# Sample-side indexer of the sparse-attention layer: block-diagonal query and weight operands, merged page-parity groups, moved buffers and new semaphore totals

A Trainium2 kernel in raw Bass, reviewed for correctness before it was run.

## The reference

~~~python
import math
import jax
import jax.numpy as jnp
from jax import lax
import numpy as np
D_MODEL = 1024
BATCH = 1
SEQ = 512
DEPTH = 2
DEC_BATCH = 8
DEC_SEQ = 8
PAST_LEN = 2048
PAGE_SIZE = 128
N_HEADS = 16
HEAD_DIM = D_MODEL // N_HEADS
KV_HEADS = 2
GROUP = N_HEADS // KV_HEADS
IDX_HEADS = 8
IDX_DIM = 64
TOPK_MAX = 256
WINDOW = 128
N_BUCKETS = 32
MAX_DISTANCE = 128
D_FF = 2688
RMS_EPS = 1e-6
Q_BLOCK = 128
N_A_LAYERS = (DEPTH + 1) // 2
N_B_LAYERS = DEPTH // 2
QW = N_HEADS * HEAD_DIM
KVW = KV_HEADS * HEAD_DIM
A_SPLITS = (QW, QW + KVW, QW + 2 * KVW, QW + 2 * KVW + IDX_HEADS * IDX_DIM,
            QW + 2 * KVW + IDX_HEADS * IDX_DIM + IDX_DIM)
A_IN = A_SPLITS[-1] + IDX_HEADS
B_SPLITS = (QW, QW + KVW)
B_IN = QW + 2 * KVW
NEG = float(np.finfo(np.float32).min)
kernel_name = 'hybrid_dsa_swa_macaron_step'
def rmsnorm(x, g):
    xf = x.astype(jnp.float32)
    y = xf * lax.rsqrt(jnp.mean(xf * xf, axis=-1, keepdims=True) + RMS_EPS)
    return (y * g.astype(jnp.float32)).astype(x.dtype)
def swiglu(h, w_gate, w_up, w_down):
    return (jax.nn.silu(h @ w_gate) * (h @ w_up)) @ w_down
def t5_bucket(dist):
    n = jnp.maximum(dist, 0)
    max_exact = N_BUCKETS // 2
    nf = jnp.maximum(n, 1).astype(jnp.float32)
    log_part = jnp.log(nf / max_exact) / math.log(MAX_DISTANCE / max_exact) * (N_BUCKETS - max_exact)
    large = jnp.minimum(max_exact + log_part.astype(jnp.int32), N_BUCKETS - 1)
    return jnp.where(n < max_exact, n, large)
def rel_bias(dist, table):
    return table[t5_bucket(dist)].astype(jnp.float32)
def sink_softmax(logits, sinks):
    s = sinks.astype(jnp.float32).reshape(KV_HEADS, GROUP, 1, 1)
    m = jnp.maximum(jnp.max(logits, axis=-1, keepdims=True), s)
    e = jnp.exp(logits - m)
    return e / (jnp.sum(e, axis=-1, keepdims=True) + jnp.exp(s - m))
def split_a(h, w_in):
    lead = h.shape[:-1]
    q, k, v, qi, ki, wi = jnp.split(h @ w_in, A_SPLITS, axis=-1)
    return (q.reshape(*lead, KV_HEADS, GROUP, HEAD_DIM), k.reshape(*lead, KV_HEADS, HEAD_DIM),
            v.reshape(*lead, KV_HEADS, HEAD_DIM), qi.reshape(*lead, IDX_HEADS, IDX_DIM), ki, wi)
def split_b(h, w_in):
    lead = h.shape[:-1]
    q, k, v = jnp.split(h @ w_in, B_SPLITS, axis=-1)
    return (q.reshape(*lead, KV_HEADS, GROUP, HEAD_DIM), k.reshape(*lead, KV_HEADS, HEAD_DIM),
            v.reshape(*lead, KV_HEADS, HEAD_DIM))
def indexer_scores(qi, wi, ki):
    dots = jnp.einsum('bthd,bsd->bths', qi, ki).astype(jnp.float32) * IDX_DIM ** -0.5
    return jnp.einsum('bths,bth->bts', jax.nn.relu(dots), wi.astype(jnp.float32) * IDX_HEADS ** -0.5)
def sparse_attend(q, k_sel, v_sel, dist, table):
    bias = rel_bias(dist, table)
    bias = jnp.moveaxis(bias.reshape(*bias.shape[:-1], KV_HEADS, GROUP), -3, -1)
    logits = jnp.einsum('btngd,btjnd->btngj', q, k_sel).astype(jnp.float32) * HEAD_DIM ** -0.5 + bias
    logits = jnp.where((dist >= 0)[:, :, None, None, :], logits, NEG)
    p = jax.nn.softmax(logits, axis=-1).astype(v_sel.dtype)
    o = jnp.einsum('btngj,btjnd->btngd', p, v_sel)
    return o.reshape(*o.shape[:2], QW)
def dsa_prompt(h, w_in, w_out, table):
    b, t, _ = h.shape
    q, k, v, qi, ki, wi = split_a(h, w_in)
    topk = min(TOPK_MAX, t // 4)
    n_blk = t // Q_BLOCK
    key_pos = jnp.arange(t, dtype=jnp.int32)
    bidx = jnp.arange(b)[:, None, None]
    def to_blocks(a):
        return jnp.moveaxis(a.reshape(b, n_blk, Q_BLOCK, *a.shape[2:]), 1, 0)
    def block(args):
        qb, qib, wib, qpos = args
        scores = indexer_scores(qib, wib, ki)
        scores = jnp.where(key_pos[None, None, :] <= qpos[None, :, None], scores, NEG)
        _, sel = lax.top_k(scores, topk)
        dist = qpos[None, :, None] - sel
        return sparse_attend(qb, k[bidx, sel], v[bidx, sel], dist, table)
    out = lax.map(block, (to_blocks(q), to_blocks(qi), to_blocks(wi), key_pos.reshape(n_blk, Q_BLOCK)))
    out = jnp.moveaxis(out, 0, 1).reshape(b, t, QW)
    return out @ w_out, jnp.stack([k, v], axis=2), ki
def dsa_sample(h, cache_kv, cache_idx, layer, page_table, w_in, w_out, table):
    b, tn, _ = h.shape
    past = page_table.shape[1] * PAGE_SIZE
    topk = min(TOPK_MAX, (past + tn) // 4)
    q, k, v, qi, ki, wi = split_a(h, w_in)
    kv_new = jnp.stack([k, v], axis=2)
    ki_all = jnp.concatenate([cache_idx[layer, page_table].reshape(b, past, IDX_DIM), ki], axis=1)
    qpos = past + jnp.arange(tn, dtype=jnp.int32)
    key_pos = jnp.arange(past + tn, dtype=jnp.int32)
    scores = indexer_scores(qi, wi, ki_all)
    scores = jnp.where(key_pos[None, None, :] <= qpos[None, :, None], scores, NEG)
    _, sel = lax.top_k(scores, topk)
    bidx = jnp.arange(b)[:, None, None]
    sel_past = jnp.minimum(sel, past - 1)
    phys = page_table[bidx, sel_past // PAGE_SIZE]
    kv_past = cache_kv[layer, phys, sel_past % PAGE_SIZE]
    kv_cur = kv_new[bidx, jnp.clip(sel - past, 0, tn - 1)]
    kv_sel = jnp.where((sel < past)[..., None, None, None], kv_past, kv_cur)
    dist = qpos[None, :, None] - sel
    out = sparse_attend(q, kv_sel[..., 0, :, :], kv_sel[..., 1, :, :], dist, table)
    return out @ w_out, kv_new, ki
def swa_prompt(h, w_in, w_out, sinks, table):
    b, t, _ = h.shape
    n_blk = t // WINDOW
    q, k, v = split_b(h, w_in)
    qb = q.reshape(b, n_blk, WINDOW, KV_HEADS, GROUP, HEAD_DIM)
    def band(a):
        ab = a.reshape(b, n_blk, WINDOW, KV_HEADS, HEAD_DIM)
        prev = jnp.concatenate([jnp.zeros_like(ab[:, :1]), ab[:, :-1]], axis=1)
        return jnp.concatenate([prev, ab], axis=2)
    kb, vb = band(k), band(v)
    qloc = jnp.arange(WINDOW, dtype=jnp.int32)[:, None] + WINDOW
    kloc = jnp.arange(2 * WINDOW, dtype=jnp.int32)[None, :]
    dist = qloc - kloc
    valid = (dist >= 0) & (dist <= WINDOW)
    first = (jnp.arange(n_blk) == 0)[:, None, None]
    valid = valid[None] & ~(first & (kloc < WINDOW)[None])
    bias = jnp.transpose(rel_bias(dist, table).reshape(WINDOW, 2 * WINDOW, KV_HEADS, GROUP), (2, 3, 0, 1))
    logits = jnp.einsum('bcqngd,bcknd->bcngqk', qb, kb).astype(jnp.float32) * HEAD_DIM ** -0.5 + bias
    logits = jnp.where(valid[None, :, None, None], logits, NEG)
    p = sink_softmax(logits, sinks).astype(vb.dtype)
    o = jnp.einsum('bcngqk,bcknd->bcqngd', p, vb).reshape(b, t, QW)
    kv = jnp.stack([k, v], axis=2)
    return o @ w_out, kv[:, t - WINDOW:]
def swa_sample(h, state, past, w_in, w_out, sinks, table):
    b, tn, _ = h.shape
    q, k, v = split_b(h, w_in)
    kv_all = jnp.concatenate([state, jnp.stack([k, v], axis=2)], axis=1)
    qpos = past + jnp.arange(tn, dtype=jnp.int32)
    kpos = past - WINDOW + jnp.arange(WINDOW + tn, dtype=jnp.int32)
    dist = qpos[:, None] - kpos[None, :]
    valid = (dist >= 0) & (dist <= WINDOW)
    bias = jnp.transpose(rel_bias(dist, table).reshape(tn, WINDOW + tn, KV_HEADS, GROUP), (2, 3, 0, 1))
    logits = jnp.einsum('bqngd,bknd->bngqk', q, kv_all[:, :, 0]).astype(jnp.float32) * HEAD_DIM ** -0.5 + bias
    logits = jnp.where(valid, logits, NEG)
    p = sink_softmax(logits, sinks).astype(kv_all.dtype)
    o = jnp.einsum('bngqk,bknd->bqngd', p, kv_all[:, :, 1]).reshape(b, tn, QW)
    return o @ w_out, kv_all[:, tn:]
def setup_inputs(seed: int = 0) -> dict:
    key = jax.random.key(seed)
    ks = jax.random.split(key, 18)
    n_pages = PAST_LEN // PAGE_SIZE
    n_pool = (5 * DEC_BATCH * n_pages) // 4
    def nrm(k, shape, scale=1.0):
        return jax.random.normal(k, shape, jnp.float32) * scale
    page_table = jax.random.permutation(ks[5], n_pool)[:DEC_BATCH * n_pages].reshape(DEC_BATCH, n_pages).astype(jnp.int32)
    return {
        'x_prompt': nrm(ks[0], (BATCH, SEQ, D_MODEL)),
        'x_sample': nrm(ks[1], (DEC_BATCH, DEC_SEQ, D_MODEL)),
        'cache_kv': nrm(ks[2], (N_A_LAYERS, n_pool, PAGE_SIZE, 2, KV_HEADS, HEAD_DIM)),
        'cache_idx': nrm(ks[3], (N_A_LAYERS, n_pool, PAGE_SIZE, IDX_DIM)),
        'state_win_kv': nrm(ks[4], (N_B_LAYERS, DEC_BATCH, WINDOW, 2, KV_HEADS, HEAD_DIM)),
        'page_table': page_table,
        'rel_bias': nrm(ks[6], (N_BUCKETS, N_HEADS), 0.5),
        'ffn_norm': 1.0 + nrm(ks[7], (DEPTH, 2, D_MODEL), 0.1),
        'ffn_w_gate': nrm(ks[8], (DEPTH, 2, D_MODEL, D_FF), D_MODEL ** -0.5),
        'ffn_w_up': nrm(ks[9], (DEPTH, 2, D_MODEL, D_FF), D_MODEL ** -0.5),
        'ffn_w_down': nrm(ks[10], (DEPTH, 2, D_FF, D_MODEL), D_FF ** -0.5),
        'mix_norm': 1.0 + nrm(ks[11], (DEPTH, D_MODEL), 0.1),
        'a_w_in': nrm(ks[12], (N_A_LAYERS, D_MODEL, A_IN), D_MODEL ** -0.5),
        'a_w_out': nrm(ks[13], (N_A_LAYERS, QW, D_MODEL), QW ** -0.5),
        'b_w_in': nrm(ks[14], (N_B_LAYERS, D_MODEL, B_IN), D_MODEL ** -0.5),
        'b_w_out': nrm(ks[15], (N_B_LAYERS, QW, D_MODEL), QW ** -0.5),
        'b_sinks': nrm(ks[16], (N_B_LAYERS, N_HEADS)),
        'final_norm': 1.0 + nrm(ks[17], (D_MODEL,), 0.1),
    }
def reference(x_prompt, x_sample, cache_kv, cache_idx, state_win_kv, page_table, rel_bias, ffn_norm,
              ffn_w_gate, ffn_w_up, ffn_w_down, mix_norm, a_w_in, a_w_out, b_w_in, b_w_out, b_sinks, final_norm):
    past = page_table.shape[1] * PAGE_SIZE
    xp, xs = x_prompt, x_sample
    kv_p, idx_p, win_p, kv_s, idx_s, win_s = [], [], [], [], [], []
    for i in range(DEPTH):
        xp = xp + 0.5 * swiglu(rmsnorm(xp, ffn_norm[i, 0]), ffn_w_gate[i, 0], ffn_w_up[i, 0], ffn_w_down[i, 0])
        xs = xs + 0.5 * swiglu(rmsnorm(xs, ffn_norm[i, 0]), ffn_w_gate[i, 0], ffn_w_up[i, 0], ffn_w_down[i, 0])
        hp = rmsnorm(xp, mix_norm[i])
        hs = rmsnorm(xs, mix_norm[i])
        j = i // 2
        if i % 2 == 0:
            yp, kvp, kip = dsa_prompt(hp, a_w_in[j], a_w_out[j], rel_bias)
            ys, kvs, kis = dsa_sample(hs, cache_kv, cache_idx, j, page_table, a_w_in[j], a_w_out[j], rel_bias)
            kv_p.append(kvp)
            idx_p.append(kip)
            kv_s.append(kvs)
            idx_s.append(kis)
        else:
            yp, wp = swa_prompt(hp, b_w_in[j], b_w_out[j], b_sinks[j], rel_bias)
            ys, ws = swa_sample(hs, state_win_kv[j], past, b_w_in[j], b_w_out[j], b_sinks[j], rel_bias)
            win_p.append(wp)
            win_s.append(ws)
        xp = xp + yp
        xs = xs + ys
        xp = xp + 0.5 * swiglu(rmsnorm(xp, ffn_norm[i, 1]), ffn_w_gate[i, 1], ffn_w_up[i, 1], ffn_w_down[i, 1])
        xs = xs + 0.5 * swiglu(rmsnorm(xs, ffn_norm[i, 1]), ffn_w_gate[i, 1], ffn_w_up[i, 1], ffn_w_down[i, 1])
    y_prompt = rmsnorm(xp, final_norm)
    y_sample = rmsnorm(xs, final_norm)
    return (y_prompt, y_sample, jnp.stack(kv_p), jnp.stack(idx_p), jnp.stack(win_p),
            jnp.stack(kv_s), jnp.stack(idx_s), jnp.stack(win_s))
_drawn_inputs = setup_inputs
def setup_inputs(seed=0):
    import zlib
    import numpy as np
    out = dict(_drawn_inputs(seed))
    spreads = {}
    factors = {'b_sinks': 5.248}
    for name, (base, spread) in spreads.items():
        noise = np.random.default_rng([zlib.crc32(name.encode()), seed]).standard_normal(out[name].shape)
        drawn = base * np.exp(spread * noise) if base else spread * noise
        out[name] = jnp.asarray(drawn.astype(out[name].dtype))
    for name, factor in factors.items():
        out[name] = (out[name] * factor).astype(out[name].dtype)
    return out
~~~

## The kernel before

This version passed the check below.

Parts that the change does not touch are left out, as marked.

~~~python
import math
from contextlib import ExitStack
import concourse.bass as bass
import numpy as np
from concourse import mybir
F32 = mybir.dt.float32
F32R = mybir.dt.float32r
BF16 = mybir.dt.bfloat16
ALU = mybir.AluOpType
ACT = mybir.ActivationFunctionType
AX = mybir.AxisListType.X
P = 128
D = 1024
ND = D // P
SEQ = 512
NQT = SEQ // P
NB, NT = 8, 8
NS = NB * NT
TOK = SEQ + NS
HALF = TOK // 2
NTT = -(-TOK // P)
FF = 2688
NF = FF // P
HEADS, HD, KVH = 16, 64, 2
GRP = HEADS // KVH
IH, IDIM = 8, 64
PAST, PAGE = 2048, 128
NPG = PAST // PAGE
NPOOL = 5 * NB * NPG // 4
KEYS = PAST + NT
NEAR = P + NT
TOPK_P = min(256, SEQ // 4)
TOPK_S = min(256, KEYS // 4)
QW, KVW = HEADS * HD, KVH * HD
A_IN = QW + 2 * KVW + IH * IDIM + IDIM + IH
EPS = 1e-6
MASK = -1.0e30
TAKEN = -3.0e38
NBUCK, MAXD = 32, 128
GW = 3 * P
SKEW = HEADS * GW
RING = 3
DB = NF // RING
GU_CHUNKS, DN_CHUNKS = 2 * NF, ND * RING
A_CHUNKS, B_CHUNKS = 1 + IH // 2 + 2 + GRP, 2 + GRP
# ... lines 46 to 54 left out
class Steps:
# ... lines 56 to 60 left out
    def settle(self):
        self.eng.wait_ge(self.sem, self.n if self.i is None else self.i * self.per + self.n)
    def done(self, ins):
        self.mark(ins)
        self.settle()
# ... lines 66 to 70 left out
def mixer_memory(sb, L):
# ... lines 72 to 74 left out
    with ExitStack() as c:
# ... lines 76 to 85 left out
        mb(c, "rsS", [P, NB])
        mb(c, "riS", [P, NB])
        mb(c, "esS", [P, NB])
        mb(c, "nsinkS", [P, 1])
        mb(c, "mx8", [P, 8])
        mb(c, "mx8p", [P, 8])
        if L == "A":
            with ExitStack() as c2:
                mb(c2, "pmask", [P, NQT - 1, SEQ], BF16)
                mb(c2, "scs", [NS, KEYS])
                mb(c2, "kiw", [P, NTT, IDIM + IH])
                mb(c2, "wis", [P, NQT, IH])
                mb(c2, "wbl", [P, NB // 2, NS])
                mb(c2, "pairm", [P, NB // 2, NS])
                mb(c2, "cmask", [P, P])
                mb(c2, "rep", [P, P])
                mb(c2, "tailm", [NS, NT])
            with ExitStack() as c2:
                mb(c2, "kv2", [P, NPG, 2 * KVW])
            mb(c, "kv2room", [P, NPG * 2 * KVW])
            with ExitStack() as c2:
                mb(c2, "kic", [P, NB, NPG // 2, PAGE])
            with ExitStack() as c2:
                mb(c2, "kv0", [P, NPG, 2 * KVW])
                mb(c2, "kv1", [P, NPG, 2 * KVW])
            with ExitStack() as c2:
                mb(c2, "scp", [P, NQT - 1, SEQ])
                mb(c2, "scp_pad", [P, NPG * 2 * KVW - (NQT - 1) * SEQ])
                mb(c2, "p", [P, 2, KVH, SEQ])
                mb(c2, "pt", [P, KVH, NQT, P])
                mb(c2, "otok", [P, GRP, KVH, HD])
            mb(c, "kvroom", [P, 2 * NPG * 2 * KVW])
            mb(c, "maskS", [NS, KEYS], BF16)
            mb(c, "selb", [NS, NB, P], BF16)
            mb(c, "qbd", [P, NB, P])
            with ExitStack() as c2:
                mb(c2, "kist", [P, 2, NPG, IDIM])
            with ExitStack() as c2:
                mb(c2, "qT", [P, GRP, TOK])
                with ExitStack() as c3:
                    mb(c3, "strip", [P, KVH, GRP, 2 * P])
                with ExitStack() as c3:
                    mb(c3, "vT", [P, TOK])
                    mb(c3, "kiT", [P, TOK])
                    mb(c3, "qiT", [P, IH // 2, TOK])
                    mb(c3, "qiS", [P, NB, IH, NT])
                    mb(c3, "r", [P, 2, SEQ])
            with ExitStack() as c2:
                mb(c2, "KT", [P, 2, PAST])
                mb(c2, "ps", [P, KEYS])
                mb(c2, "pts", [P, NPG + 1, P])
                mb(c2, "os", [P, P])
        else:
            mb(c, "kv", [P, NB, 2 * KVW])
            mb(c, "qbd", [P, NB, P])
            mb(c, "wm", [P, P])
            mb(c, "wmS", [P, NEAR])
            mb(c, "qT", [P, GRP, TOK])
# ... lines 144 to 154 left out
def bass_hybrid_step(nc, io):
    at = layout()
    ctx = ExitStack()
    with ctx:
        def sb(c, name, shape, dt=F32):
            return c.enter_context(nc.sbuf_tensor(name, shape, dt))
        def sem(name):
            return ctx.enter_context(nc.semaphore(name))
        X = sb(ctx, "X", [P, ND, TOK])
        XH = sb(ctx, "XH", [P, ND, TOK], F32R)
        XL = sb(ctx, "XL", [P, ND, TOK], F32R)
        WST = [sb(ctx, f"WST{s}", [P, ND * P]) for s in range(RING)]
        WSP = [sb(ctx, f"WSP{s}", [P, 2, ND * P], F32R) for s in range(RING)]
# ... lines 168 to 176 left out
        with ExitStack() as c:
            GH = sb(c, "GH", [P, NF, TOK], F32R)
            GL = sb(c, "GL", [P, NF, TOK], F32R)
# ... lines 180 to 188 left out
        psum = ctx.enter_context(nc.psum_tensor("psum", [P, 8, SEQ], F32))
        bank = [psum[:, k, :] for k in range(8)]
        PS = [psum[:, 2 * k:2 * k + 2, :] for k in range(4)]
        sample_logits = psum[:, 0:5, :].rearrange("p k c -> p (k c)")
        gscr = nc.dram_tensor("gscr", [P * (SKEW + 1)], F32, kind="Internal")
        kscr = nc.dram_tensor("kscr", [NB * NPG, PAGE * IDIM], F32, kind="Internal").ap()
# ... lines 195 to 209 left out
        MS = {L: {k: sem(k + L) for k in (
# ... lines 211 to 225 left out
        STAT = PS[3]
# ... lines 227 to 234 left out
        def _(sp):
            def chunk(n, i, per, parts):
                s = n % RING
                sp.wait_ge(w_split, n + 1 + per * i)
                for dst, src in parts(WST[s]):
                    sp.dma_start(dst, src).then_inc(stage_in[s], 16)
            def cols(w, c0, width=P):
                v = w.rearrange("(b p) n -> p b n", p=P)
# ... lines 243 to 345 left out
            for t in range(NTT):
                sp.wait_ge(fin_sb, t + 1)
                sp.wait_ge(fin_sbv, t + 1)
                dst = io["y_prompt"][0, t * P:(t + 1) * P, :] if t < NQT else \
                    io["y_sample"].rearrange("b t d -> (b t) d")
                sp.dma_start(dst, xtok[0:min(P, TOK - t * P), t, :]).then_inc(y_out, 16)
            sp.wait_ge(y_out, 16 * NTT)
        @block.gpsimd
# ... lines 354 to 394 left out
        def _(pe):
# ... lines 396 to 520 left out
            def paged_sample_attention(m, ms):
                ktg, ptg, ring = KT_TILES, PT_TILES, sample_order()
                LG = sample_logits
# ... lines 524 to 527 left out
                def bank_of(kind, b, k):
# ... lines 529 to 537 left out
                    return bank[5 + at_ % 2]
                def keys(b):
                    pe.wait_ge(ms[f"kv_in{b % KV_SLOTS}"], 16 * NPG * (b // KV_SLOTS + 1))
                    for k, pages in enumerate(ktg):
# ... lines 542 to 595 left out
            def window_sample_attention(m, ms):
# ... lines 597 to 612 left out
                for half in range(2):
                    for c in range(HALF_B):
                        b = half * HALF_B + c
                        pe.wait_ge(ms["psS_set"], b + 1)
                        at_ = slice(c * P, (c + 1) * P)
                        nc.tensor.transpose(bank[5 + half][:, at_], m["ps"][:, b, 0:P], ident[:, :])
                        ins = nc.tensor.transpose(bank[(7, 3)[half]][0:NT, at_], m["ps"][:, b, P:NEAR], ident[:, :])
                    ins.then_inc(ms["ptS_ps"], 1)
                for half in range(2):
                    pe.wait_ge(ms["ptS_evac"], half + 1)
                    pe.wait_ge(ms["ptnS_evac"], half + 1)
                    for c in range(HALF_B):
                        b = half * HALF_B + c
                        out = bank[(4, 0)[half]][:, c * P:(c + 1) * P]
                        mm(out, m["pts"][:, b, :], m["kv"][:, b, KVW:2 * KVW], start=True, stop=False)
                        ins = mm(out, m["ptsn"][:, b, :], m["vnew"][:, b, :], start=False, stop=True)
                    ins.then_inc(ms["pvS_ps"], 1)
                for half in range(2):
                    pe.wait_ge(ms["osS_set"], half + 1)
                    for c in range(HALF_B):
                        ins = nc.tensor.transpose(bank[1 + half][:, c * P:(c + 1) * P],
                                                  m["os"][:, half * HALF_B + c, :], ident[:, :])
                    ins.then_inc(ms["otS_ps"], 1)
                pe.wait_ge(ms["otS_evac"], 2)
            def indexer(m, ms, a0):
                u = 0
                pe.wait_ge(ms["qis_set"], 1)
                pe.wait_ge(ms["wbl_set"], 1)
                pe.wait_ge(ms["kic_set"], 2 * NB)
                pe.wait_ge(acc_evac, a0 + 3 + RING)
                groups = [(e, q) for q in range(2) for e in range(2)] + [None]
                todo = [(k, gr, j) for k, gr in enumerate(groups) for j in range(NB // 2)]
                def dots(u, k, gr, j):
                    if u > 1:
                        pe.wait_ge(ms["r_set"], u - 1)
                    else:
                        pe.wait_ge(ms["kic_set"], 2 * NB)
                    for bb in range(2):
                        b = 2 * j + bb
                        e = gr[0] if gr else 0
                        h = slice(e * IDIM, (e + 1) * IDIM)
                        w = SEQ if gr else NT
                        keys = m["kic"][h, b, 4 * gr[1]:4 * gr[1] + 4, :] if gr else \
                            m["kiT"][h, SEQ + b * NT:SEQ + (b + 1) * NT]
                        ins = mm(bank[6 + u % 2][bb * 64:(bb + 1) * 64, 0:w], m["qiS"][h, b, :, :], keys,
                                 start=True, stop=True)
                    ins.then_inc(ms["dots_ps"], 1)
                def weigh(u, k, gr, j):
                    w = SEQ if gr else NT
                    pe.wait_ge(ms["r_set"], u + 1)
                    if j == 0 and k > 1:
                        pe.wait_ge(ms["s_evac"], k - 1)
                    ins = mm(bank[4 + k % 2][0:NS, 0:w], m["wbl"][:, j, :], m["r"][:, u % 2, 0:w],
                             start=j == 0, stop=j == NB // 2 - 1)
                    ins.then_inc(ms["r_usedS"], 1)
                for u, (k, gr, j) in enumerate(todo):
                    dots(u, k, gr, j)
                    if u:
                        weigh(u - 1, *todo[u - 1])
                weigh(u, *todo[u])
                u = len(todo)
                for i in range(1, NQT):
                    for h in range(IH):
                        pe.wait_ge(ms["r_set"], u - 1)
                        s = slice(h % 2 * IDIM, (h % 2 + 1) * IDIM)
                        mm(bank[6 + u % 2][:, 0:(i + 1) * P], m["qiT"][s, h // 2, i * P:(i + 1) * P],
                           m["kiT"][s, 0:(i + 1) * P], start=True, stop=True).then_inc(ms["dots_ps"], 1)
                        u += 1
                pe.wait_ge(ms["r_set"], u)
            pe.wait_ge(const_in, 16 * N_CONST)
            pe.wait_ge(ones_set, 1)
            nc.tensor.transpose(bank[6][:, 0:7 * ND], grows[:, :], ident[0:7 * ND, 0:7 * ND]).then_inc(gain_ps, 1)
            mm(bank[7][0:HEADS, 0:GW], tabx[:, :], coef[:, :], start=True, stop=True).then_inc(g_ps, 1)
            pe.wait_ge(x_in, 16 * NTT)
            for d in range(ND):
# ... lines 688 to 699 left out
            pe.wait_ge(rstd_done, e)
            for c in range(1 + IH // 2):
                project(n0 + c, a0 + c, None, 0, IDIM + IH if c == 0 else P)
                if c:
                    for b in (2 * c - 2, 2 * c - 1):
                        pe.wait_ge(ms[f"kist_in{b % 2}"], 16 * (b // 2 + 1))
                        for h in range(2):
                            if b:
                                pe.wait_ge(ms["kic_set"], 2 * b - 1 + h)
                            for k in range(4):
                                ins = nc.tensor.transpose(
                                    bank[6 + h][:, k * P:(k + 1) * P],
                                    m["kist"][:, b % 2, 8 * h + 2 * k:8 * h + 2 * k + 2, :], ident[:, :])
                            ins.then_inc(ms["kict_ps"], 1)
            pe.wait_ge(ms["kic_set"], 2 * NB)
            for t in range(NTT):
                w = min(P, TOK - t * P)
                nc.tensor.transpose(bank[6][0:w, t * 72:t * 72 + IDIM], m["kiT"][0:IDIM, t * P:t * P + w],
                                    ident[0:IDIM, 0:IDIM])
                ins = nc.tensor.transpose(bank[6][0:w, t * 72 + IDIM:(t + 1) * 72],
                                          sq[IDIM:IDIM + IH, t * P:t * P + w], ident[IDIM:IDIM + IH, IDIM:IDIM + IH])
            ins.then_inc(ms["kiw_ps"], 1)
            pe.wait_ge(ms["mix_in"], 16 * N_MIX["A"])
            mm(bank[7][:, 0:NS], m["rep"][IDIM:IDIM + IH, :], sq[IDIM:IDIM + IH, SEQ:TOK], start=True, stop=True)\
                .then_inc(ms["rep_ps"], 1)
            pe.wait_ge(ms["kiw_sb"], 1)
            indexer(m, ms, a0)
            c = 1 + IH // 2
            pe.wait_ge(ms["s_evac"], 5)
            for c in range(c, c + 3):
                project(n0 + c, a0 + c, None, 0, P)
            mixer_new_rows(m, ms, a0 + c, 6)
            for c in range(c + 1, A_CHUNKS):
                project(n0 + c, a0 + c, None, 0, P)
            aend = a0 + A_CHUNKS
            prompt_attention("A", m, ms, aend)
            paged_sample_attention(m, ms)
            project_out("outA", aend)
            ffn("ffn1")
            ffn("ffn2")
            m, ms = mixers["B"], MS["B"]
# ... lines 741 to 770 left out
        def _(act):
# ... lines 772 to 843 left out
            def paged_sample_attention(m, ms):
                ring = sample_order()
                def keys(b):
                    for k, pages in enumerate(KT_TILES):
                        act.wait_ge(ms["ktS_ps"], b * KT_GROUPS + k + 1)
# ... lines 849 to 874 left out
            def window_sample_attention(m, ms):
# ... lines 876 to 886 left out
                for half in range(2):
                    act.wait_ge(ms["ptS_ps"], half + 1)
                    fn(m["ptsn"][:, half * HALF_B:(half + 1) * HALF_B, :].rearrange("p b k -> p (b k)"),
                       bank[(7, 3)[half]][0:NT, :], ACT.Copy).then_inc(ms["ptnS_evac"], 1)
            for dst, src in ((ident[:, :], io["c_ident"]), (grows[0:4 * ND, :], io["ffn_norm"].rearrange(
                    "l s (d p) -> (l s d) p", p=P)), (grows[4 * ND:6 * ND, :], io["mix_norm"].rearrange(
                    "l (d p) -> (l d) p", p=P)), (grows[6 * ND:7 * ND, :], io["final_norm"].rearrange(
                    "(d p) -> d p", p=P)), (tabx[0:NBUCK, :], io["rel_bias"]), (coef[:, :], io["c_coef"])):
                act.dma_start(dst, src).then_inc(const_in, 16)
            for t in range(NTT):
                src = io["x_prompt"][0, t * P:(t + 1) * P, :] if t < NQT else \
                    io["x_sample"].rearrange("b t d -> (b t) d")
                act.dma_start(xtok[0:src.shape[0], t, :], src).then_inc(x_in, 16)
            act.wait_ge(gain_ps, 1)
            fn(gains[:, :], bank[6][:, 0:7 * ND], ACT.Copy).then_inc(gain_set, 1)
            act.wait_ge(g_ps, 1)
            fn(gvec[:, :], bank[7][0:HEADS, 0:GW], ACT.Copy).then_inc(g_set, 1)
            act.wait_ge(g_set, 1)
            act.dma_start(bass.AP(tensor=gscr, offset=0, ap=[[GW, HEADS], [SKEW + 1, P], [1, GW]]),
                          gvec[:, :].unsqueeze(1).to_broadcast([HEADS, P, GW])).then_inc(g_out, 16)
            act.wait_ge(gain_set, 1)
            update(0)
            act.wait_ge(g_out, 16)
            ffn("ffn0")
            update(1)
            m, ms = mixers["A"], MS["A"]
            act.wait_ge(w_used, over("ffn0"))
            act.wait_ge(gh_ready, gh_base("ffn1"))
            for name, key in (("pairm", "c_pairm"), ("cmask", "c_cmask"), ("rep", "c_rep"), ("tailm", "c_tailm")):
                dst = m[name]
                dst = dst.rearrange("p a b -> p (a b)") if name == "pairm" else dst[:, :]
                act.dma_start(dst, io[key]).then_inc(ms["mix_in"], 16)
            root(1)
            for b in range(NB):
                for h in range(2):
                    act.wait_ge(ms["kict_ps"], 2 * b + h + 1)
                    fn(m["kic"][:, b, 4 * h:4 * h + 4, :].rearrange("p a b -> p (a b)"), bank[6 + h][:, :], ACT.Copy)\
                        .then_inc(ms["kic_set"], 1)
            act.wait_ge(ms["kiw_ps"], 1)
            kw = IDIM + IH
            fn(m["kiw"][:, 0:NQT, :].rearrange("p a b -> p (a b)"), bank[6][:, 0:NQT * kw], ACT.Copy)
            fn(m["kiw"][0:NS, NQT, :], bank[6][0:NS, NQT * kw:NTT * kw], ACT.Copy).then_inc(ms["kiw_sb"], 1)
            act.wait_ge(ms["kiw_sb"], 1)
            act.dma_start(io["new_idx_prompt"][0, 0].rearrange("(t p) d -> p t d", p=P),
                          m["kiw"][:, 0:NQT, 0:IDIM]).then_inc(kiw_out, 16)
            act.dma_start(io["new_idx_sample"][0].rearrange("b t d -> (b t) d"), m["kiw"][0:NS, NQT, 0:IDIM])\
                .then_inc(kiw_out, 16)
            nS = 5 * NB // 2
            for u in range(nS + (NQT - 1) * IH):
                act.wait_ge(ms["dots_ps"], u + 1)
                if 1 < u < nS + 2:
                    act.wait_ge(ms["r_usedS"], u - 1)
                elif u >= nS + 2:
                    act.wait_ge(ms["r_usedP"], u - nS - 1)
                w = (NT if u >= nS - NB // 2 else SEQ) if u < nS else ((u - nS) // IH + 2) * P
                fn(m["r"][:, u % 2, 0:w], bank[6 + u % 2][:, 0:w], ACT.Relu, scale=IDIM ** -0.5)\
                    .then_inc(ms["r_set"], 1)
            copy_rows(m, ms, "A")
            act.dma_start(io["new_kv_prompt"][0, 0].rearrange("(t p) s n d -> p t (s n d)", p=P),
                          m["kvtok"][:, 0:NQT, :]).then_inc(kv_out, 16)
            act.dma_start(io["new_kv_sample"][0].rearrange("b t s n d -> (b t) (s n d)"), m["kvtok"][0:NS, NQT, :])\
                .then_inc(kv_out, 16)
            act.wait_ge(ms["r_usedP"], (NQT - 1) * IH)
            act.wait_ge(ms["cm_used"], NQT - 1)
            act.wait_ge(kiw_out, 32)
            attention_loads(m, ms)
            prompt_attention("A", m, ms)
            paged_sample_attention(m, ms)
            act.wait_ge(kv_out, 32)
            update(2, deferred=True)
            ffn("ffn1")
            update(3)
# ... lines 959 to 967 left out
            sinks, last = io["b_sinks"][0], io["rel_bias"][NBUCK - 1]
            for dst, src in ((m["wm"][:, :], io["c_wmask"]), (m["wmS"][:, :], io["c_wmaskS"])):
                act.dma_start(dst, src).then_inc(ms["mix_in"], 16)
            with nc.allow_non_contiguous_dma(reason="16 numbers, spread over the rows of the heads"):
                for row, wide, tall in ((sinks, m["nsink"], m["nsinkS"][:, :]), (last, m["es"], m["esS"][:, 0:1])):
                    act.dma_start(wide.rearrange("p n g -> p (n g)"),
                                  bass.AP(tensor=row.tensor, offset=row.offset, ap=[[0, P], [1, HEADS]]))\
                        .then_inc(ms["mix_in"], 16)
                    act.dma_start(tall, bass.AP(tensor=row.tensor, offset=row.offset,
                                                ap=[[1, HEADS], [0, NT], [1, 1]])).then_inc(ms["mix_in"], 16)
            root(4)
            copy_rows(m, ms, "B")
# ... lines 980 to 982 left out
            act.dma_start(io["new_win_sample"][0, :, P - NT:P].rearrange("b k s n d -> b k (s n d)"),
                          m["kvtok"][0:NS, NQT, :]).then_inc(kv_out, 16)
            prompt_attention("B", m, ms)
            window_sample_attention(m, ms)
# ... lines 987 to 999 left out
        def _(dve):
            tt, stt, ts = nc.vector.tensor_tensor, nc.vector.scalar_tensor_tensor, nc.vector.tensor_scalar
            steps = Steps(dve, dve_step)
            def update(e, scale=1.0, aend=0, used_at=None, deferred=False):
# ... lines 1004 to 1007 left out
                def rest(d):
# ... lines 1009 to 1011 left out
                    else:
                        dve.wait_ge(ssum_done, 8 * e + d)
                        tt(ssum[:, :], ssum[:, :], sq[:, :], ALU.add).then_inc(ssum_done, 1)
                    if e in norm_of and not deferred:
                        low(d)
                    if e == 6:
                        ts(X[:, d, :], X[:, d, :], gain(6, d), None, ALU.mult).then_inc(fin_x, 1)
                def arrive(d):
                    dve.wait_ge(xt_done, d + 1)
                    nc.vector.tensor_copy(X[:, d, 0:SEQ], PS[d % RING][:, 0, :])
                    nc.vector.tensor_copy(X[:, d, SEQ:TOK], PS[d % RING][:, 1, 0:NS]).then_inc(x_upd, 1)
                if e == 0:
                    arrive(0)
# ... lines 1025 to 1036 left out
            def rms(e):
                dve.wait_ge(stat_done, e + 1)
                ts(halves(rstd[:, :]), STAT[:, :, 0:HALF], 1.0 / D, EPS, ALU.mult, ALU.add).then_inc(var_done, 1)
                dve.wait_ge(sd_done, e + 1)
                nc.vector.reciprocal(rstd[:, :], rstd[:, :]).then_inc(rstd_done, 1)
                dve.wait_ge(rstd_done, e + 1)
            def ffn(name):
                n0, a0, e = at[name]
                rms(e - 1)
                with dve.Fori(0, NF // RING) as i:
                    steps.loop(i, 2 * RING)
                    for j in range(RING):
# ... lines 1049 to 1051 left out
                        dve.wait_ge(w_used, used(n) + k)
                        tt(halves(g), acc(a), halves(rstd[:, :]), ALU.mult).then_inc(acc_evac, 1)
                        dve.wait_ge(w_used, used(n + 1) + k)
                        dve.wait_ge(gh_ready, gh_base(name) + j + RING * i)
                        tt(halves(us[:, :]), acc(a + 1), halves(rstd[:, :]), ALU.mult).then_inc(acc_evac, 1)
                        dve.wait_ge(acc_evac, RING + a + 2 + k)
                        dve.wait_ge(silu_done, gh_base(name) + j + RING * i)
# ... lines 1059 to 1075 left out
            def block_diagonal(m, ms, aend):
# ... lines 1077 to 1082 left out
                ins.then_inc(ms["qbd_set"], 1)
            def select(scores, mask, done):
                ts(mask, scores, TAKEN / 2, MASK, ALU.is_gt, ALU.mult).then_inc(done, 1)
            def top8(scores, mx8):
                steps.done(nc.vector.max(mx8, scores))
# ... lines 1088 to 1090 left out
            def prompt_attention(L, m, ms, between, after):
# ... lines 1092 to 1104 left out
                def outputs(i):
                    for h in range(2):
# ... lines 1107 to 1109 left out
                        steps.done(nc.vector.tensor_copy(XH[s], src))
                        tt(XL[s], src, XH[s].bitcast(F32), ALU.subtract).then_inc(ms["ot_evac"], 1)
                for u, (i, g) in enumerate(units):
                    if g == 0:
# ... lines 1114 to 1125 left out
                    if L == "B" and g == GRP - 1:
                        dve.wait_ge(ms["nm_set"], u + 1)
                        if i:
                            dve.wait_ge(ms["es_set"], i)
                        tt(m["es"][:, :, :], m["nm"][:, i], m["nsink"][:, :, :], ALU.subtract).then_inc(ms["es_in"], 1)
                    if g == 1 and i:
                        outputs(i - 1)
# ... lines 1133 to 1137 left out
            def paged_sample_attention(m, ms):
# ... lines 1139 to 1158 left out
                for b in range(NB):
# ... lines 1160 to 1178 left out
                    dve.wait_ge(ms["pvS_ps"], b + 1)
                    ts(m["os"][:, :], bank[7][:, 0:P], ri, None, ALU.mult).then_inc(ms["osS_set"], 1)
                outputs(NB - 1)
            def window_sample_attention(m, ms):
                for k, group in enumerate(LOGIT_GROUPS):
# ... lines 1184 to 1188 left out
                    steps.done(nc.vector.tensor_reduce(nm, lg, AX, ALU.max, negate=True))
                    tt(nm, nm, m["nsinkS"][:, :].to_broadcast([P, n]), ALU.min).then_inc(ms["nmS_set"], 1)
                dve.wait_ge(ms["nmS_set"], len(LOGIT_GROUPS))
                tt(m["esS"][:, :], m["nmS"][:, :], m["nsinkS"][:, :].to_broadcast([P, NB]), ALU.subtract)\
# ... lines 1193 to 1200 left out
                for half in range(2):
                    dve.wait_ge(ms["pvS_ps"], half + 1)
                    of = slice(half * HALF_B, (half + 1) * HALF_B)
                    tt(m["os"][:, of, :], bank[(4, 0)[half]].rearrange("p (b d) -> p b d", b=HALF_B),
                       m["riS"][:, of].unsqueeze(2).to_broadcast([P, HALF_B, P]), ALU.mult).then_inc(ms["osS_set"], 1)
                for half in range(2):
                    dve.wait_ge(ms["otS_ps"], half + 1)
                    part = []
                    for n in range(KVH):
                        h = slice(n * HD, (n + 1) * HD)
                        src = bank[1 + half][h, :].rearrange("p (b c) -> p b c", b=HALF_B)[:, :, n * HD:(n + 1) * HD]
                        t0 = SEQ + half * HALF_B * NT
                        high, low = (Z[h, 0:GRP, t0:t0 + HALF_B * NT].rearrange("p g (b t) -> p g b t", b=HALF_B)
                                     for Z in (XH, XL))
                        part.append((src.rearrange("p b (g t) -> p g b t", g=GRP), high, low))
                    for src, high, low in part:
                        steps.mark(nc.vector.tensor_copy(high, src))
                    steps.settle()
                    for src, high, low in part:
                        ins = tt(low, src, high.bitcast(F32), ALU.subtract)
                    ins.then_inc(ms["otS_evac"], 1)
            nc.vector.memset(tabx[NBUCK:NBUCK + 1, :], MASK)
            nc.vector.memset(ones[:, :], 1.0).then_inc(ones_set, 1)
            dve.wait_ge(gain_set, 1)
            update(0)
            ffn("ffn0")
            m, ms = mixers["A"], MS["A"]
            n0, a0, e = at["inA"]
            rms(e - 1)
            lo, hi, both = slice(0, IDIM), slice(IDIM, 2 * IDIM), slice(0, P)
            wi = slice(IDIM, IDIM + IH)
            project(n0, a0, [(lo, m["kiT"][lo, :], 1.0), (lo, m["kiT"][hi, :], 1.0), (wi, sq[wi, :], 1.0)])
            for c in range(IH // 2):
                project(n0 + 1 + c, a0 + 1 + c, [(both, m["qiT"][:, c, :], 1.0)])
            dve.wait_ge(acc_evac, a0 + 1 + IH // 2 + RING)
            for src in range(2):
                for dst in range(2):
                    s, d = slice(src * 64, src * 64 + 64), slice(dst * 64, dst * 64 + 64)
                    for c in range(IH // 2):
                        ins = nc.vector.tensor_copy(m["qiS"][d, :, 2 * c + src, :],
                                                    m["qiT"][s, c, SEQ:TOK].rearrange("p (b t) -> p b t", b=NB))
            ins.then_inc(ms["qis_set"], 1)
            dve.wait_ge(ms["rep_ps"], 1)
            dve.wait_ge(ms["mix_in"], 16 * N_MIX["A"])
            for j in range(NB // 2):
                ins = tt(m["wbl"][:, j, :], bank[7][:, 0:NS], m["pairm"][:, j, :], ALU.mult)
            ins.then_inc(ms["wbl_set"], 1)
            dve.wait_ge(ms["kiw_sb"], 1)
            steps.done(ts(m["wis"][:, :, :], m["kiw"][:, 0:NQT, IDIM:IDIM + IH], IH ** -0.5, None, ALU.mult))
            scs = m["scs"]
            pages = scs[:, 0:PAST].rearrange("s (r e c) -> s r e c", e=2, c=PAGE)
            for k in range(5):
                dve.wait_ge(ms["r_usedS"], (k + 1) * NB // 2)
                bk = bank[4 + k % 2]
                if k < 4:
                    nc.vector.tensor_copy(pages[:, 4 * (k // 2):4 * (k // 2) + 4, k % 2, :],
                                          bk[0:NS, :].rearrange("s (r c) -> s r c", r=4)).then_inc(ms["s_evac"], 1)
                else:
                    tt(scs[:, PAST:KEYS], bk[0:NS, 0:NT], m["tailm"][:, :], ALU.add).then_inc(ms["s_evac"], 1)
            k = rounds = 0
            dve.wait_ge(ms["s_evac"], 5)
            for i in range(1, NQT):
                s = m["scp"][:, i - 1, 0:(i + 1) * P]
                for h in range(IH):
                    dve.wait_ge(ms["r_set"], 5 * NB // 2 + k + 1)
                    r, w = m["r"][:, k % 2, 0:(i + 1) * P], m["wis"][:, i, h:h + 1]
                    if h == 0:
                        ins = ts(s, r, w, None, ALU.mult)
                    else:
                        dve.wait_ge(ms["r_usedP"], k)
                        ins = stt(s, r, w, s, ALU.mult, ALU.add)
                    ins.then_inc(ms["r_usedP"], 1)
                    k += 1
                dve.wait_ge(ms["r_usedP"], k)
                diag = m["scp"][:, i - 1, i * P:(i + 1) * P]
                ins = tt(diag, diag, m["cmask"][:, :], ALU.add)
                ins.then_inc(ms["cm_used"], 1)
                top8(scs[:, :], m["mx8"][0:NS, :])
                rounds += 1
            dve.wait_ge(ms["cm_used"], NQT - 1)
            c = 1 + IH // 2
            for k, name in enumerate(("kT", "vT")):
                top8(scs[:, :], m["mx8"][0:NS, :])
                project(n0 + c + k, a0 + c + k, [(both, m[name][:, :], 1.0)])
                rounds += 1
            for g in range(GRP):
                project(n0 + c + 2 + g, a0 + c + 2 + g, [(both, m["qT"][:, g, :], HD ** -0.5)])
                top8(scs[:, :], m["mx8"][0:NS, :])
                rounds += 1
            block_diagonal(m, ms, a0 + A_CHUNKS)
# ... lines 1291 to 1338 left out
            block_diagonal(m, ms, a0 + B_CHUNKS)
            dve.wait_ge(ms["mix_in"], 16 * N_MIX["B"])
            dve.wait_ge(ms["strip_in"], 16 * (1 + HEADS))
            steps.mark(tt(m["nsink"][:, :, :], m["es"][:, :, :], m["nsink"][:, :, :], ALU.subtract))
# ... lines 1343 to 1355 left out
            ts(rstdt[:, 0:NQT], STAT[:, 0, 0:NQT], 1.0 / D, EPS, ALU.mult, ALU.add)
            ts(rstdt[0:NS, NQT:NTT], STAT[0:NS, 0, NQT:NTT], 1.0 / D, EPS, ALU.mult, ALU.add).then_inc(var_done, 1)
            dve.wait_ge(sd_done, 7)
            nc.vector.reciprocal(rstdt[:, :], rstdt[:, :]).then_inc(rstd_done, 1)
# ... lines 1360 to 1365 left out
LAST_ROUNDS = GRP - 3
ROUNDS_AFTER = [TOPK_P // 8 * (g + 1) // (LAST_ROUNDS + 1) - TOPK_P // 8 * g // (LAST_ROUNDS + 1)
                if g <= LAST_ROUNDS else 0 for g in range(GRP)]
KV_SLOTS = 3
FIN_BANKS = 6
HALF_B = NB // 2
LOGIT_GROUPS = [list(range(NB))[k:k + 3] for k in range(0, NB, 3)]
# ... lines 1373 to 1375 left out
KT_TILES = [list(range(NPG))[k:k + 4] for k in range(0, NPG, 4)]
PT_TILES = [list(range(NPG + 1))[k:k + 4] for k in range(0, NPG + 1, 4)]
KT_GROUPS, PT_GROUPS = len(KT_TILES), len(PT_TILES)
ACT_GROUPS = 2
# ... lines 1380 to 1386 left out
def constants():
    p, c = np.arange(P)[:, None], np.arange(P)[None, :]
    coef = np.zeros((NBUCK + 1, GW), np.float32)
    half = NBUCK // 2
    for m in range(GW):
        n = 2 * P - 1 - m
        if n < 0:
            coef[NBUCK, m] = 1.0
            continue
        log = np.log(np.float32(max(n, 1)) / np.float32(half)) / np.float32(math.log(MAXD / half))
        bucket = n if n < half else min(half + int(log * np.float32(NBUCK - half)), NBUCK - 1)
        coef[bucket, m] += 1.0
        coef[NBUCK - 1, m] -= 1.0
    rep = np.zeros((P, P), np.float32)
    pairm = np.zeros((P, NB // 2, NS), np.float32)
    selb = np.zeros((NS, NB, P), np.float32)
    for bb in range(2):
        for h in range(IH):
            for t in range(NT):
                row = bb * 64 + h * NT + t
                rep[IDIM + h, row] = 1.0
                for j in range(NB // 2):
                    pairm[row, j, (2 * j + bb) * NT + t] = np.float32(IH ** -0.5)
    for b in range(NB):
        for row in range(P):
            selb[b * NT + row % NT, b, row] = 1.0
    ns = np.arange(NS)[:, None]
    return {
        "c_ident": np.eye(P, dtype=np.float32), "c_coef": coef, "c_rep": rep,
        "c_pairm": pairm.reshape(P, -1), "c_selb": selb.reshape(NS, -1),
        "c_cmask": np.where(c > p, MASK, 0.0).astype(np.float32),
        "c_wmask": np.where(c < p, MASK, 0.0).astype(np.float32),
        "c_tailm": np.where(np.arange(NT)[None, :] > ns % NT, MASK, 0.0).astype(np.float32),
        "c_wmaskS": np.where(np.arange(NEAR)[None, :] < p % NT, MASK, 0.0).astype(np.float32),
    }
N_CONST = 6
N_MIX = {"A": 4, "B": 6}
_OUTS = [("y_prompt", (1, SEQ, D)), ("y_sample", (NB, NT, D)), ("new_kv_prompt", (1, 1, SEQ, 2, KVH, HD)),
         ("new_idx_prompt", (1, 1, SEQ, IDIM)), ("new_win_prompt", (1, 1, P, 2, KVH, HD)),
         ("new_kv_sample", (1, NB, NT, 2, KVH, HD)), ("new_idx_sample", (1, NB, NT, IDIM)),
         ("new_win_sample", (1, NB, P, 2, KVH, HD))]
def kernel(**inputs):
# ... lines 1429 to 1431 left out
    arrays, io = {}, {}
    given = {name: np.ascontiguousarray(a) for name, a in inputs.items()}
    given.update(constants())
    for name, a in given.items():
        arrays[f"in_{name}"] = a
        io[name] = nc.dram_tensor(f"in_{name}", a.shape, mybir.dt.from_np(a.dtype), kind="ExternalInput").ap()
    for name, shape in _OUTS:
        io[name] = nc.dram_tensor(f"out_{name}", shape, F32, kind="ExternalOutput").ap()
# ... lines 1440 to 1443 left out
~~~

## The change

The indexer scores for the decode tokens used 64-row contractions, with even and odd pages in separate passes. The new version stores the index queries block-diagonally over page parity. One full 128×128 stationary operand then scores an even and an odd page together for one sequence, and a matching block-diagonal weight matrix sums the heads into 128 output rows. This cuts the score evacuations from five to three. `qiS` and `wbl` move next to `kist`, and the wide `pairm` constant becomes the small `tokm`.

~~~diff
--- before.py
+++ after.py
@@ -94,10 +94,9 @@
                 mb(c2, "pmask", [P, NQT - 1, SEQ], BF16)
                 mb(c2, "scs", [NS, KEYS])
                 mb(c2, "kiw", [P, NTT, IDIM + IH])
                 mb(c2, "wis", [P, NQT, IH])
-                mb(c2, "wbl", [P, NB // 2, NS])
-                mb(c2, "pairm", [P, NB // 2, NS])
+                mb(c2, "tokm", [P, NT])
                 mb(c2, "cmask", [P, P])
                 mb(c2, "rep", [P, P])
                 mb(c2, "tailm", [NS, NT])
             with ExitStack() as c2:
@@ -119,17 +118,18 @@
             mb(c, "selb", [NS, NB, P], BF16)
             mb(c, "qbd", [P, NB, P])
             with ExitStack() as c2:
                 mb(c2, "kist", [P, 2, NPG, IDIM])
+                mb(c2, "qiS", [P, NB, 2, IH, NT])
+                mb(c2, "wbl", [P, NB, 2, NS])
             with ExitStack() as c2:
                 mb(c2, "qT", [P, GRP, TOK])
                 with ExitStack() as c3:
                     mb(c3, "strip", [P, KVH, GRP, 2 * P])
                 with ExitStack() as c3:
                     mb(c3, "vT", [P, TOK])
                     mb(c3, "kiT", [P, TOK])
                     mb(c3, "qiT", [P, IH // 2, TOK])
-                    mb(c3, "qiS", [P, NB, IH, NT])
                     mb(c3, "r", [P, 2, SEQ])
             with ExitStack() as c2:
                 mb(c2, "KT", [P, 2, PAST])
                 mb(c2, "ps", [P, KEYS])
@@ -639,35 +639,27 @@
                 pe.wait_ge(ms["qis_set"], 1)
                 pe.wait_ge(ms["wbl_set"], 1)
                 pe.wait_ge(ms["kic_set"], 2 * NB)
                 pe.wait_ge(acc_evac, a0 + 3 + RING)
-                groups = [(e, q) for q in range(2) for e in range(2)] + [None]
-                todo = [(k, gr, j) for k, gr in enumerate(groups) for j in range(NB // 2)]
-                def dots(u, k, gr, j):
+                todo = [(k, b) for k in range(3) for b in range(NB)]
+                def dots(u, k, b):
                     if u > 1:
                         pe.wait_ge(ms["r_set"], u - 1)
+                    if k < 2:
+                        w, keys = SEQ, m["kic"][:, b, 4 * k:4 * k + 4, :]
                     else:
-                        pe.wait_ge(ms["kic_set"], 2 * NB)
-                    for bb in range(2):
-                        b = 2 * j + bb
-                        e = gr[0] if gr else 0
-                        h = slice(e * IDIM, (e + 1) * IDIM)
-                        w = SEQ if gr else NT
-                        keys = m["kic"][h, b, 4 * gr[1]:4 * gr[1] + 4, :] if gr else \
-                            m["kiT"][h, SEQ + b * NT:SEQ + (b + 1) * NT]
-                        ins = mm(bank[6 + u % 2][bb * 64:(bb + 1) * 64, 0:w], m["qiS"][h, b, :, :], keys,
-                                 start=True, stop=True)
-                    ins.then_inc(ms["dots_ps"], 1)
-                def weigh(u, k, gr, j):
-                    w = SEQ if gr else NT
+                        w, keys = NT, m["kiT"][:, SEQ + b * NT:SEQ + (b + 1) * NT]
+                    mm(bank[6 + u % 2][:, 0:w], m["qiS"][:, b].rearrange("p e h t -> p (e h t)"), keys,
+                       start=True, stop=True).then_inc(ms["dots_ps"], 1)
+                def weigh(u, k, b):
+                    w, rows = (SEQ, P) if k < 2 else (NT, NS)
                     pe.wait_ge(ms["r_set"], u + 1)
-                    if j == 0 and k > 1:
+                    if b == 0 and k > 1:
                         pe.wait_ge(ms["s_evac"], k - 1)
-                    ins = mm(bank[4 + k % 2][0:NS, 0:w], m["wbl"][:, j, :], m["r"][:, u % 2, 0:w],
-                             start=j == 0, stop=j == NB // 2 - 1)
-                    ins.then_inc(ms["r_usedS"], 1)
-                for u, (k, gr, j) in enumerate(todo):
-                    dots(u, k, gr, j)
+                    mm(bank[4 + k % 2][0:rows, 0:w], m["wbl"][:, b].rearrange("p e s -> p (e s)")[:, 0:rows],
+                       m["r"][:, u % 2, 0:w], start=b == 0, stop=b == NB - 1).then_inc(ms["r_usedS"], 1)
+                for u, (k, b) in enumerate(todo):
+                    dots(u, k, b)
                     if u:
                         weigh(u - 1, *todo[u - 1])
                 weigh(u, *todo[u])
                 u = len(todo)
@@ -724,9 +716,9 @@
                 .then_inc(ms["rep_ps"], 1)
             pe.wait_ge(ms["kiw_sb"], 1)
             indexer(m, ms, a0)
             c = 1 + IH // 2
-            pe.wait_ge(ms["s_evac"], 5)
+            pe.wait_ge(ms["s_evac"], 3)
             for c in range(c, c + 3):
                 project(n0 + c, a0 + c, None, 0, P)
             mixer_new_rows(m, ms, a0 + c, 6)
             for c in range(c + 1, A_CHUNKS):
@@ -911,12 +903,10 @@
             update(1)
             m, ms = mixers["A"], MS["A"]
             act.wait_ge(w_used, over("ffn0"))
             act.wait_ge(gh_ready, gh_base("ffn1"))
-            for name, key in (("pairm", "c_pairm"), ("cmask", "c_cmask"), ("rep", "c_rep"), ("tailm", "c_tailm")):
-                dst = m[name]
-                dst = dst.rearrange("p a b -> p (a b)") if name == "pairm" else dst[:, :]
-                act.dma_start(dst, io[key]).then_inc(ms["mix_in"], 16)
+            for name, key in (("tokm", "c_tokm"), ("cmask", "c_cmask"), ("rep", "c_rep"), ("tailm", "c_tailm")):
+                act.dma_start(m[name][:, :], io[key]).then_inc(ms["mix_in"], 16)
             root(1)
             for b in range(NB):
                 for h in range(2):
                     act.wait_ge(ms["kict_ps"], 2 * b + h + 1)
@@ -930,16 +920,16 @@
             act.dma_start(io["new_idx_prompt"][0, 0].rearrange("(t p) d -> p t d", p=P),
                           m["kiw"][:, 0:NQT, 0:IDIM]).then_inc(kiw_out, 16)
             act.dma_start(io["new_idx_sample"][0].rearrange("b t d -> (b t) d"), m["kiw"][0:NS, NQT, 0:IDIM])\
                 .then_inc(kiw_out, 16)
-            nS = 5 * NB // 2
+            nS = 3 * NB
             for u in range(nS + (NQT - 1) * IH):
                 act.wait_ge(ms["dots_ps"], u + 1)
                 if 1 < u < nS + 2:
                     act.wait_ge(ms["r_usedS"], u - 1)
                 elif u >= nS + 2:
                     act.wait_ge(ms["r_usedP"], u - nS - 1)
-                w = (NT if u >= nS - NB // 2 else SEQ) if u < nS else ((u - nS) // IH + 2) * P
+                w = (NT if u >= 2 * NB else SEQ) if u < nS else ((u - nS) // IH + 2) * P
                 fn(m["r"][:, u % 2, 0:w], bank[6 + u % 2][:, 0:w], ACT.Relu, scale=IDIM ** -0.5)\
                     .then_inc(ms["r_set"], 1)
             copy_rows(m, ms, "A")
             act.dma_start(io["new_kv_prompt"][0, 0].rearrange("(t p) s n d -> p t (s n d)", p=P),
@@ -1232,38 +1222,44 @@
             project(n0, a0, [(lo, m["kiT"][lo, :], 1.0), (lo, m["kiT"][hi, :], 1.0), (wi, sq[wi, :], 1.0)])
             for c in range(IH // 2):
                 project(n0 + 1 + c, a0 + 1 + c, [(both, m["qiT"][:, c, :], 1.0)])
             dve.wait_ge(acc_evac, a0 + 1 + IH // 2 + RING)
+            nc.vector.memset(m["qiS"][:, :], 0.0)
+            steps.done(nc.vector.memset(m["wbl"][:, :], 0.0))
             for src in range(2):
                 for dst in range(2):
                     s, d = slice(src * 64, src * 64 + 64), slice(dst * 64, dst * 64 + 64)
                     for c in range(IH // 2):
-                        ins = nc.vector.tensor_copy(m["qiS"][d, :, 2 * c + src, :],
+                        ins = nc.vector.tensor_copy(m["qiS"][d, :, dst, 2 * c + src, :],
                                                     m["qiT"][s, c, SEQ:TOK].rearrange("p (b t) -> p b t", b=NB))
             ins.then_inc(ms["qis_set"], 1)
             dve.wait_ge(ms["rep_ps"], 1)
             dve.wait_ge(ms["mix_in"], 16 * N_MIX["A"])
-            for j in range(NB // 2):
-                ins = tt(m["wbl"][:, j, :], bank[7][:, 0:NS], m["pairm"][:, j, :], ALU.mult)
+            for b in range(NB):
+                for half in range(2):
+                    h, own = slice(half * 64, half * 64 + 64), slice(b * NT, (b + 1) * NT)
+                    ins = tt(m["wbl"][h, b, half, own], bank[7][h, own], m["tokm"][h, :], ALU.mult)
             ins.then_inc(ms["wbl_set"], 1)
             dve.wait_ge(ms["kiw_sb"], 1)
             steps.done(ts(m["wis"][:, :, :], m["kiw"][:, 0:NQT, IDIM:IDIM + IH], IH ** -0.5, None, ALU.mult))
             scs = m["scs"]
             pages = scs[:, 0:PAST].rearrange("s (r e c) -> s r e c", e=2, c=PAGE)
-            for k in range(5):
-                dve.wait_ge(ms["r_usedS"], (k + 1) * NB // 2)
+            for k in range(3):
+                dve.wait_ge(ms["r_usedS"], (k + 1) * NB)
                 bk = bank[4 + k % 2]
-                if k < 4:
-                    nc.vector.tensor_copy(pages[:, 4 * (k // 2):4 * (k // 2) + 4, k % 2, :],
-                                          bk[0:NS, :].rearrange("s (r c) -> s r c", r=4)).then_inc(ms["s_evac"], 1)
+                if k < 2:
+                    for e in range(2):
+                        ins = nc.vector.tensor_copy(pages[:, 4 * k:4 * k + 4, e, :],
+                                                    bk[e * NS:(e + 1) * NS, :].rearrange("s (r c) -> s r c", r=4))
+                    ins.then_inc(ms["s_evac"], 1)
                 else:
                     tt(scs[:, PAST:KEYS], bk[0:NS, 0:NT], m["tailm"][:, :], ALU.add).then_inc(ms["s_evac"], 1)
             k = rounds = 0
-            dve.wait_ge(ms["s_evac"], 5)
+            dve.wait_ge(ms["s_evac"], 3)
             for i in range(1, NQT):
                 s = m["scp"][:, i - 1, 0:(i + 1) * P]
                 for h in range(IH):
-                    dve.wait_ge(ms["r_set"], 5 * NB // 2 + k + 1)
+                    dve.wait_ge(ms["r_set"], 3 * NB + k + 1)
                     r, w = m["r"][:, k % 2, 0:(i + 1) * P], m["wis"][:, i, h:h + 1]
                     if h == 0:
                         ins = ts(s, r, w, None, ALU.mult)
                     else:
@@ -1397,24 +1393,23 @@
         bucket = n if n < half else min(half + int(log * np.float32(NBUCK - half)), NBUCK - 1)
         coef[bucket, m] += 1.0
         coef[NBUCK - 1, m] -= 1.0
     rep = np.zeros((P, P), np.float32)
-    pairm = np.zeros((P, NB // 2, NS), np.float32)
+    tokm = np.zeros((P, NT), np.float32)
     selb = np.zeros((NS, NB, P), np.float32)
     for bb in range(2):
         for h in range(IH):
             for t in range(NT):
                 row = bb * 64 + h * NT + t
                 rep[IDIM + h, row] = 1.0
-                for j in range(NB // 2):
-                    pairm[row, j, (2 * j + bb) * NT + t] = np.float32(IH ** -0.5)
+                tokm[row, t] = np.float32(IH ** -0.5)
     for b in range(NB):
         for row in range(P):
             selb[b * NT + row % NT, b, row] = 1.0
     ns = np.arange(NS)[:, None]
     return {
         "c_ident": np.eye(P, dtype=np.float32), "c_coef": coef, "c_rep": rep,
-        "c_pairm": pairm.reshape(P, -1), "c_selb": selb.reshape(NS, -1),
+        "c_tokm": tokm, "c_selb": selb.reshape(NS, -1),
         "c_cmask": np.where(c > p, MASK, 0.0).astype(np.float32),
         "c_wmask": np.where(c < p, MASK, 0.0).astype(np.float32),
         "c_tailm": np.where(np.arange(NT)[None, :] > ns % NT, MASK, 0.0).astype(np.float32),
         "c_wmaskS": np.where(np.arange(NEAR)[None, :] < p % NT, MASK, 0.0).astype(np.float32),
~~~

## The check

The check is the build for the chip, then a run in the instruction-level simulator with its race detector on. The run must end, and the outputs must be finite and agree with the reference within bounds. The ways it can end:

A. it passes
B. a data race: two accesses to the same memory (SBUF, PSUM or DRAM) that nothing orders, a PSUM bank conflict among them
C. a semaphore race: a wait that different increments can meet, or an increment or clear that is not ordered with a wait and can change what the wait sees
D. deadlock or hang: instructions wait on each other for ever, whether the build finds the cycle, the simulator stops, or the run times out
E. NaN or inf turns up in an output or on the way
F. wrong values: finite, but they differ from the reference by more than the check allows
G. a read of memory that was never written or still holds another tile's data, or an access out of bounds
H. the build refuses the kernel: no space, an operand or instruction that the hardware rules do not allow, or a check of the builder such as low-precision accumulation
I. the chip stops the program with an error

## The review, before the run

**Memory.** Per partition, `kist` takes 2048 floats, and the new `qiS` and `wbl` take 1024 each, ending at offset 4096. `qT` later overlays the same base with 8·576 = 4608 floats. `vT`, `kiT`, `qiT` and `r` therefore start past both new buffers. The `kv2room` group shrinks from 3992 to 3488 floats, still inside 4096. The `qT` branch shrinks from 9600 to 9088.

**Overlay of `qT` on `qiS` and `wbl`.** DVE writes `qT` only after `dve.wait_ge(ms["r_usedS"], (k + 1) * NB)` has reached 24, which the last `weigh` raises. The last sample `dots` comes before that `weigh` on PE, and it also reaches DVE through `dots_ps` and `r_set`. Both readers are finished. The earlier tenant, GH/GL of ffn0, was read by PE before the projections that DVE has already awaited.

**`strip` over `r`.** `r` now sits at 3456..4480 of its group, so the 4096-float `strip` covers more of it. ACT waits for `r_usedP` = 24 before `attention_loads`. Its own relu loop has already waited for `r_usedS` = 24 at u = 25. No reader or writer of `r` is left.

**Zero fill.** `qiS` is memset, then `wbl` under `steps.done`. The second memset's increment covers the first, because DVE completes in order. The same idiom already serves `tabx` and `ones`. The partial overwrites are then ordered, and the off-diagonal blocks are never read unwritten.

**Counts.**
- There are 24 sample units and 24 prompt units. `dots(u)` waits for `r_set` ≥ u−1, which frees bank 6+u%2.
- ACT at u waits for `r_usedS` ≥ u−1, at most 24, then for `r_usedP` ≥ u−25.
- `nS` = 24 is even, so DVE's `k % 2` still matches `u % 2`.
- Width switches to NT at u = 16 = 2·NB, matching `k == 2`.
- The `s_evac` total is 3, and both final waits ask for 3.
- The dropped `kic_set` wait in `dots` is still present at the head of `indexer`.
- No wait depends on a later step, so there is no cycle.

**Banks.** `weigh` uses bank 4, then 5, then 4. The third group waits for `s_evac` ≥ 1, raised by the second of the two copies from bank 4. DVE reads one bank while PE writes the other. Bank 7 is released by `wbl_set` before `dots(1)` writes it. Bank 6 is released by `kiw_sb`.

**Layout.** `kic` row e·64+d at slot r holds page 2r+e. `qiS[d, :, dst, 2*c+src, :]` is nonzero only where the parity block matches the partition half, so dots row e·64+h·8+t carries parity e. `wbl[h, b, half, own]` gets wi·8^-0.5 at t alone, so output row e·64+s is one token's score for parity e. The copy to `pages[:, 4*k:4*k+4, e, :]` restores page order. For e = 1 it moves partitions 64..127 to 0..63, a shift the code already used for `qiS`.

**Tail.** Both halves of `kiT` hold the same keys. Columns 0:64 of `wbl` are nonzero only on the lower half, so each new key counts once.

**Accumulation.** For `k < 2`, `start=b == 0` covers 128 rows × 512 columns of one bank, so the first matmul clears all four quadrants. The Trainium skill's PSUM page says a first matmul clears the bank across the quadrants it writes; no second group is open in that bank.

**Numerics.** The contraction only gains exact zeros. Rounding could flip a near-tied 256th key, but the earlier form carried the same risk.

**Operands.** `c_tokm` is [128, 8], matching `tokm`, and `N_MIX["A"]` stays 4. Stationary operands are at most 128×128 and outputs fit one bank. `wbl` is built from one PSUM and one SBUF input.

**Least trust.** The memset `m["qiS"][:, :]` names four free dimensions. The SBUF page describes an operand as a 4-D pattern plus a channel count, and these dimensions are contiguous, so it should be accepted. The second doubt is that lines left out might still use an old count or a removed name.

Chances: A 88%, B 3%, C 1%, D 1%, E 1%, F 2%, G 1%, H 3%, I 0%.

Forecast: A.

## The result

The version passed the check.

## Which parts matter

Each of these was run through the same check:

- the change without its part at lines 131 to 728 (from `mb(c3, "qiS", [P, NB, IH, NT])`) of the kernel before: was refused by the build ("ValueError: Tensor name 'qiSA' already used (TensorDebugInfo(tensor_name='qiSA', format='', shape=VecI64([128, 8, 2, 8, 8]))) /   line 189, in bass_hybrid_step: mixers = {L: mixer_memory(sb, L) for L in "AB"} /   line 132, in mixer_memory: mb(c3, "qiS", [P, NB, IH, NT])")

## Why

The check passed, so these are the places where the change could have failed and the lines that held it up.

**Index operands beside `kist`.** `mb(c2, "qiS", ...)` and `mb(c2, "wbl", ...)` follow `kist` in the same `ExitStack`. They lie after its 2048 floats per partition and end at 4096. This matters because PE transposes the last `kist` pages after `project(n0 + c, a0 + c, ...)` for c = 4. DVE clears `qiS` once it has evacuated that same chunk, so `kist` can still be in use. Giving the two operands a sibling block over `kist` would have let the memset overwrite unread pages (not run).

**`qT` over both operands.** `qT` reaches 4608 floats from the same base. DVE writes it only after its evacuation loop has passed `dve.wait_ge(ms["r_usedS"], (k + 1) * NB)` with k = 2, which is 24. The last `weigh` makes that increment, and every sample `dots` precedes it on PE. PE also projects the chunks that fill `qT` only after `indexer` returns, so this wait is not the only order between them.

**Zero blocks.** The block-diagonal form needs its off-diagonal blocks to be zero. The memset of `qiS` and `steps.done(nc.vector.memset(m["wbl"][:, :], 0.0))` stand before the partial writes. Without them the full 128-row contraction would read bytes that `qiS` and `wbl` never wrote (not run).

**Counts.**
- Three groups of eight sequences give 24 units. PE's `todo`, ACT's `nS = 3 * NB` and DVE's `3 * NB + k + 1` agree.
- ACT narrows at u = 16, where `k` becomes 2 on PE.
- `s_evac` now rises three times, and both final waits ask for 3. A wait left at 5 could never be met (not run).
- 24 is even, so `k % 2` on DVE still picks the half of `r` that ACT fills with `u % 2`.

**Score banks.** Each of the first two score groups now takes two copies to empty, one per parity. For these, only `ins` after the loop over `e` raises `s_evac`. PE returns to bank 4 for the third group after `s_evac` ≥ 1, so both copies from bank 4 are done. An increment on the first copy would have freed the bank while the second could still read it; here the third group writes only rows 0..63 and the second copy reads rows 64..127, other quadrants of the bank (not run).

**Layout.** Slot r of `kic` holds page 2r on the lower 64 rows and page 2r+1 on the upper. The `dst` index in `m["qiS"][d, :, dst, ...]` keeps each parity in its own 64 columns. `wbl[h, b, half, own]` sends each parity to its own 64 output rows, and `pages[:, 4 * k:4 * k + 4, e, :]` restores page order. In the tail `[:, 0:rows]` takes only the parity-0 columns, whose upper rows are zero. The new keys, present in both halves of `kiT`, therefore count once.

**Accumulation.** Each token's output row gets a nonzero term from its own sequence only; the other seven matmuls add zeros. `start=b == 0` covers every row of the group. This agrees with the PSUM page of the Trainium skill: a first matmul clears the bank in the quadrants it writes, and no other group is open there.

The run with lines 131 to 728 undone was refused with "Tensor name 'qiSA' already used". It shows that the old declaration must go. It stopped before any instruction was built, so it says nothing about the changed waits or loops in that span. The remaining points rest on reading the code and on the pass of the whole. The evidence does not show how near any 256th key is to a tie, or whether another input would pass.

## On a chip

A simulator pass leaves open whether the chip's rounding in the fp32 index dots could change which near-tied key is kept; nothing shown settles this. It also leaves open whether the merged passes are faster on the chip, for which no timing is shown.

## The review in hindsight

The forecast was right. Two steps decided it. The first was the count of 24 sample units, carried through PE, ACT and DVE together with the `s_evac` total of 3. The second was the memory map, which placed `qiS` and `wbl` after `kist` and tied the later `qT` overlay to `r_usedS` at 24.

The review also closed the point most specific to this change: the release of bank 4 is "raised by the second of the two copies from bank 4". It followed the parity blocks through `kic`, `qiS`, `wbl` and `pages`, and checked that the doubled keys of the tail count once.

Its place of least trust, the memset `m["qiS"][:, :]` over four free dimensions, was a fair doubt about the build's rules. The pass shows that the form is accepted.

One step is thin. The memory paragraph gives the offsets of `kist` and its neighbours but does not say that `kist` may still be in use when DVE clears `qiS`. The offsets do answer that, so the conclusion stands.

## What to carry to other kernels

When passes are merged, recount the units once and carry that number through every engine's waits, width switches and ping-pong parity. If emptying a bank now takes several copies, check that the release comes after the last one. When a buffer moves in an overlaid memory plan, look both at what is live beside it at its first write and at what later covers it. Remove the old declaration with the move, because a name given twice to `nc.sbuf_tensor`, as `sb` gives it here, is refused by the build.
